# A change to a kernel

A Trainium2 kernel in Tile. Each change is traced through the code before it is run; then its result is given, and at the end why.

## The inputs

From the reference program:

~~~python
D_MODEL = 1024
BATCH = 1
SEQ = 2048
DEPTH = 1
N_MIXERS = 3
HEAD_DIM = 64
N_HEADS = D_MODEL // HEAD_DIM
REL_BUCKETS = 32
REL_MAX_DIST = 2048
Q_BLOCK = 128
LN_EPS = 1e-5
GLA_HEADS = 4
GLA_DK = D_MODEL // 2 // GLA_HEADS
GLA_DV = D_MODEL // GLA_HEADS
GLA_GATE_RANK = 16
GLA_TAU = 16.0
GLA_CHUNK = 64
GLA_IN = 2 * GLA_HEADS * GLA_DK + 2 * GLA_HEADS * GLA_DV + GLA_GATE_RANK
NSA_KV_GROUPS = 4
NSA_Q_PER_KV = N_HEADS // NSA_KV_GROUPS
CMP_LEN = 32
CMP_STRIDE = 16
CMP_HIDDEN = 256
SEL_LEN = 64
SEL_TOP = 16
WIN_LEN = 512
NSA_IN = N_HEADS * HEAD_DIM + 6 * NSA_KV_GROUPS * HEAD_DIM + 3 * N_HEADS
DIL_GROUPS = ((128, 1), (512, 4), (2048, 16))
DIL_IN = len(DIL_GROUPS) * 3 * N_HEADS * HEAD_DIM
D_FF = 2816
CONV_W = 3
DN_ALPHA = (2 * DEPTH) ** 0.25
DN_BETA = (8 * DEPTH) ** -0.25
kernel_name = "hybrid_gla_nsa_dilated_deepnorm"
_drawn_inputs = setup_inputs
def setup_inputs(seed: int = 0) -> dict:
    key = jax.random.key(seed)
    keys = iter(jax.random.split(key, 32))
    def nrm(shape, std):
        return std * jax.random.normal(next(keys), shape, jnp.float32)
    n_a, n_b, n_c = (len(range(m, DEPTH, N_MIXERS)) for m in range(N_MIXERS))
    D = D_MODEL
    hd = N_HEADS * HEAD_DIM
    return {
        'x': nrm((BATCH, SEQ, D), 1.0),
        'c': nrm((BATCH, D), 1.0),
        'rel_table': nrm((REL_BUCKETS, N_HEADS), 0.5),
        'mod_w': nrm((DEPTH, 2, D, 3 * D), 0.5 * D ** -0.5),
        'mod_b': nrm((DEPTH, 2, 3 * D), 0.02),
        'ln_g': 1.0 + nrm((DEPTH, 2, D), 0.02),
        'ln_b': nrm((DEPTH, 2, D), 0.02),
        'gla_w_in': nrm((n_a, D, GLA_IN), D ** -0.5),
        'gla_w_a2': nrm((n_a, GLA_GATE_RANK, GLA_HEADS * GLA_DK), GLA_GATE_RANK ** -0.5),
        'gla_b_a': nrm((n_a, GLA_HEADS * GLA_DK), 0.1),
        'gla_norm_g': 1.0 + nrm((n_a, GLA_DV), 0.02),
        'gla_w_o': nrm((n_a, GLA_HEADS * GLA_DV, D), DN_BETA * (GLA_HEADS * GLA_DV) ** -0.5),
        'nsa_w_in': nrm((n_b, D, NSA_IN), D ** -0.5),
        'nsa_cmp_pe': nrm((n_b, 2, CMP_LEN, HEAD_DIM), 0.1),
        'nsa_cmp_w1': nrm((n_b, 2, CMP_LEN * HEAD_DIM, CMP_HIDDEN), (CMP_LEN * HEAD_DIM) ** -0.5),
        'nsa_cmp_b1': nrm((n_b, 2, CMP_HIDDEN), 0.02),
        'nsa_cmp_w2': nrm((n_b, 2, CMP_HIDDEN, HEAD_DIM), CMP_HIDDEN ** -0.5),
        'nsa_w_o': nrm((n_b, hd, D), DN_BETA * hd ** -0.5),
        'dil_w_in': nrm((n_c, D, DIL_IN), D ** -0.5),
        'dil_w_o': nrm((n_c, hd, D), DN_BETA * hd ** -0.5),
        'ffn_w_up': nrm((DEPTH, D, 2 * D_FF), D ** -0.5),
        'ffn_conv_w': nrm((DEPTH, CONV_W, D_FF), CONV_W ** -0.5),
        'ffn_conv_b': nrm((DEPTH, D_FF), 0.02),
        'ffn_w_down': nrm((DEPTH, D_FF, D), DN_BETA * D_FF ** -0.5),
    }
def setup_inputs(seed=0):
    import zlib
    import numpy as np
    out = dict(_drawn_inputs(seed))
    spreads = {}
    factors = {'gla_b_a': 3.161, 'gla_norm_g': 21.464, 'ffn_conv_b': 8.0}
    for name, (base, spread) in spreads.items():
        noise = np.random.default_rng([zlib.crc32(name.encode()), seed]).standard_normal(out[name].shape)
        drawn = base * np.exp(spread * noise) if base else spread * noise
        out[name] = __import__('jax').numpy.asarray(drawn.astype(out[name].dtype))
    for name, factor in factors.items():
        out[name] = (out[name] * factor).astype(out[name].dtype)
    return out
~~~

## The kernel

This version passes the check below. Parts that the changes do not touch are left out, as marked.

~~~python
from contextlib import ExitStack
import concourse.bass as bass
import concourse.tile as tile
from concourse import mybir
from concourse.masks import make_identity
from concourse._compat import with_exitstack
F32 = mybir.dt.float32
F32R = mybir.dt.float32r
U32 = mybir.dt.uint32
AF = mybir.ActivationFunctionType
ALU = mybir.AluOpType
PSUM = bass.MemoryType.PSUM
DRAM = bass.MemoryType.DRAM
P = 128
D = 1024
S = 2048
KT = D // P
NH = 4
DV = 256
TB = 512
NTB = S // TB
CH = 64
DFF = 2816
NJ = DFF // P
# ... lines 25 to 56 left out
):
    nc = tc.nc
    load = nc.sync.dma_start
    store = nc.sync.dma_start
    const = ctx.enter_context(tc.tile_pool(name="const", bufs=1))
    smp = ctx.enter_context(tc.tile_pool(name="smp", bufs=6))
    rawp = ctx.enter_context(tc.tile_pool(name="rawp", bufs=4))
    hlp = ctx.enter_context(tc.tile_pool(name="hlp", bufs=4))
    t2p = ctx.enter_context(tc.tile_pool(name="t2p", bufs=5))
    zp = ctx.enter_context(tc.tile_pool(name="zp", bufs=4))
    ps = ctx.enter_context(tc.tile_pool(name="ps", bufs=1, space=PSUM))
    dram = ctx.enter_context(tc.tile_pool(name="dram", bufs=1, space=DRAM))
    def order(later, earlier):
        tc.add_manual_dep(later.ins, earlier.ins.name,
                          mybir.DependencyInfo(mybir.DependencyClass.NoSync, mybir.DependencyReason.DATA),
                          reason="issue order")
    def load_later(dst, src):
        order(load(dst, src), stream_loads[-1])
    def psum(tag, bufs=1):
        return ps.tile([P, 512], F32, tag=tag, name="ps_" + tag, bufs=bufs)
    def raw_tile(name="raw"):
        return rawp.tile([P, 1024], F32, tag="raw", name=name)
    def z_tile(name="z"):
        return zp.tile([P, 1024], F32, tag="z", name=name)
# ... lines 81 to 89 left out
    def split(h, l, src, lsrc=None):
        accs["copy"] = nc.scalar.copy(h, src)
        if "last" in accs:
            order(accs["copy"], accs["last"])
        return nc.vector.tensor_tensor(l, src if lsrc is None else lsrc, h.bitcast(F32), op=ALU.subtract)
# ... lines 95 to 98 left out
    stream = []
# ... lines 100 to 105 left out
    accs = {}
    def load_unit():
        src = stream[len(stream_loads)][0]
        raw = src() if callable(src) else raw_tile()
        stream_loads.append(None if callable(src) else load(raw, src))
        loaded.append(raw)
    def issue(n):
        while len(issued) < min(n, len(stream), stop[0]):
# ... lines 114 to 121 left out
            raw = loaded.pop(0)
# ... lines 123 to 163 left out
    cw_sb = const.tile([P, NJ, 3], F32, name="cw_sb")
    cb_sb = const.tile([P, NJ], F32, name="cb_sb")
# ... lines 166 to 174 left out
    wq_d = [dram.tile([P, 2, 1024], F32, name=f"wq_d{n}") for n in range(16)]
# ... lines 176 to 178 left out
    xm1_d = [[dram.tile([P, 1024], F32, name=f"xm1_d{t}_{r}") for r in range(4)] for t in range(NTB)]
# ... lines 180 to 183 left out
    e_d = [[dram.tile([P, 1024], F32, name=f"e_d{t}_{h}") for h in range(NH)] for t in range(NTB)]
    g_d = [[dram.tile([P, 1024], F32, name=f"g_d{t}_{h}") for h in range(NH)] for t in range(NTB)]
    xm2_d = [[dram.tile([P, 2, TB], F32, name=f"xm2_d{t}_{k}") for k in range(4)] for t in range(NTB)]
    G2_d = dram.tile([P, D], F32, name="G2_d")
    def mod_load(t, s, pr, q):
        src = mws[s, 2 * pr:2 * pr + 2, q // 2, :, q % 2 * 512:q % 2 * 512 + 512]
        load(t.rearrange("p (k c) -> p k c", k=2), src.rearrange("k p c -> p k c"))
    def mod_row(raws, dk):
        return raws[dk // 2].rearrange("p (k d c) -> p k d c", k=2, d=2)[:, :, dk % 2]
    def mod_row1(s, pr, raws, after):
        accs[s, pr] = t2p.tile([P, 2, 256], F32, tag="t2", name="macc")
        order(nc.scalar.activation(accs[s, pr], mod_row(raws, 0), AF.Copy, scale=cs[:, 0:1]), after)
    def mod_acc(s):
        return t2p.tile([P, 2, 256], F32, tag="t2", name="macc")
    def mod_cols(s, pr, qs, raws=None, rows=range(KT), seq=None, after=None):
        if raws is None or s == 1:
            raws = {} if raws is None else raws
            for q in qs:
                raws[q] = raw_tile("mraw")
                mod_load(raws[q], s, pr, q)
        for dk in rows:
            if dk // 2 not in qs:
                continue
            wk = mod_row(raws, dk)
            sc = cs[:, dk:dk + 1]
            if dk == 0:
                accs[s, pr] = mod_acc(s)
                i = nc.vector.tensor_scalar(accs[s, pr], wk, sc, None, op0=ALU.mult)
            else:
                acc = accs[s, pr]
                i = nc.vector.scalar_tensor_tensor(acc, wk, sc, acc, op0=ALU.mult, op1=ALU.add)
            if seq is not None:
                seq(i)
            if after is not None:
                order(i, after)
                after = None
            accs["mod"] = i
    def mod_fin(s, pr, pm=None):
        acc = accs.pop((s, pr))
# ... lines 223 to 225 left out
        for c in range(4):
            mm = nc.tensor.matmul(pm[:, c:c + 1], acc[:, c // 2, c % 2 * P:c % 2 * P + P], one,
                                  start=not resumed, stop=True, skip_group_check=resumed)
        return mm, nc.vector.tensor_tensor(md[:, s, 2 * pr:2 * pr + 2], pm[:, 0:4].rearrange("p (k c) -> p k c", k=2),
# ... lines 230 to 238 stand in the diff
        else:
            nc.vector.scalar_tensor_tensor(acc, raw, cs[:, dk:dk + 1], acc, op0=ALU.mult, op1=ALU.add)
    def gate_end(s, gs):
        mb = raw_tile("graw")
        load(mb, mbg[s:s + 1].partition_broadcast(P))
        for hf in range(2):
            pm = psum("w", 4)
            sl = slice(hf * 512, hf * 512 + 512)
            nc.tensor.matmul(pm, ones, gs["acc"][:, sl], start=True, stop=True)
            nc.vector.scalar_tensor_tensor(gs["acc"][:, sl], pm, 1.0, mb[:, sl], op0=ALU.add, op1=ALU.add)
# ... lines 249 to 252 left out
    def x_pre(hf, pr):
        b11, b21, b22, b12 = [(raw_tile if hf == 0 else z_tile)("xp") for _ in range(4)]
# ... lines 255 to 265 left out
    PROD = (0, 1, 5, 4, 6, 3, 2)
    def u_tile(up, name="U"):
        return up.tile([P, 1032], F32, tag="U", name=name, bufs=2)
    def x_stage(up, hf, i):
        raws = []
        for pr in range(2):
            if hf == 0 and i in PROD[:4]:
                r = u_tile(up, "xs")[:, 0:1024]
            else:
                r = z_tile("xs")
# ... lines 276 to 281 left out
    def x_tile(pool, i):
        tag = "xa" if i in PROD[:4] else "xb"
        return pool.tile([P, 2, 1024], F32R, tag=tag, name="xc", bufs=8 if tag == "xa" else 6)
    def x_fill(pool, X, i, raws, tiles=()):
        X[i] = []
        for pr in range(2):
# ... lines 288 to 294 left out
    lo, hi = slice(0, 512), slice(512, 1024)
# ... lines 296 to 299 left out
        return dict(hf=hf, j=j, wu=wu, wg=wg, d2=wh_d[j], d3=ws_d[j])
# ... lines 301 to 322 left out
    def at_unit(u, fn, *a):
        steps.setdefault(u, []).append((fn, a))
# ... lines 325 to 338 left out
    def w_h1(W):
        W["h1"] = hl_tile("h1")
        split(W["h1"][:, 0], W["h1"][:, 1], W["wg"])
# ... lines 342 to 352 left out
    def keep(po, name):
        t = t2p.tile([P, 512], F32, tag="t2", name=name)
        return t, nc.scalar.copy(t, po)
    pad = ctx.enter_context(tc.tile_pool(name="pad", bufs=1, side="right"))
# ... lines 357 to 366 stand in the diff
            return evp.tile([P, 1024], F32, tag="ev", name=name, bufs=4)
        def modulate(r, pr):
            for k in range(2):
                kt = 2 * pr + k
                rk = r[:, k * 512:k * 512 + 512]
                nc.scalar.activation(rk, rk, AF.Identity, bias=md[:, 0, kt, 0:1], scale=md[:, 0, kt, 1:2])
        for n in range(8):
            stream.append((wab[n], None, None, None))
        RAW = {0: 0, 1: 2, 3: 6}
        vraw = {}
        for hf in range(2):
            for i in PROD:
                for u in range(2):
                    src = wab[8 + RAW[i] + u] if i in RAW else wvc_d[i][u]
                    if hf == 0 and i in (0, 1, 5, 4):
                        src = lambda u=u, k={0: 0, 1: 1, 5: 0, 4: 3}[i]: vraw[u][k]
                    stream.append((src, None, None, None))
        V0, R0, V1, R1, B0 = 0, 14, 34, 48, 68
# ... lines 385 to 394 left out
            xr = z_tile("xraw")
# ... lines 396 to 402 left out
        def spin(n, pm, after=None):
            for _ in range(n):
# ... lines 405 to 407 left out
                after = mm
            return after
        def at_decays(u, tb, heads):
            at_unit(u - 2, a3_load, tb)
            at_unit(u, decays, tb, heads)
# ... lines 413 to 420 left out
        mod_cols(0, 0, range(4), start[0][0], [dk for dk in range(KT) if dk not in dict(PE_ROWS)], seq=seq)
# ... lines 422 to 433 left out
        def waw_tile(pool, tag, bufs):
            return pool.tile([P, KT, 128], F32R, tag=tag, name="waw", bufs=bufs)[:, :, 0:96]
        waw_v = waw_d.rearrange("p (k c) -> p k c", k=KT)[:, :, 0:96]
        waw = waw_tile(evp, "h3", 1)
        def make_waw():
            wv = waw.rearrange("p k (r c) -> p k r c", r=3)
            wb = war[:, :, None, :].to_broadcast([P, KT, 3, 16])
            cast = nc.scalar.copy(wv[:, :, :, 0:16], wb)
            order(cast, dve[-1])
            yield cast
            nc.vector.tensor_tensor(wv[:, :, :, 16:32], wb, wv[:, :, :, 0:16].bitcast(F32), op=ALU.subtract)
            store(waw_v, waw.bitcast(F32))
        w2s = smx.tile([96, 512], F32R, name="w2s")
        def make_w2s():
            w2r = t2p.tile([96, 512], F32, tag="t2", name="w2r")
            load(w2r, wa2)
            order(nc.scalar.copy(w2s, w2r), accs["last"])
            nc.vector.tensor_tensor(w2s[64:96], w2r[64:96], w2s[64:96].bitcast(F32), op=ALU.subtract)
        smask = smx.tile([P, TB], F32, name="smask")
        nc.vector.memset(smask, 1.0)
        nc.vector.memset(smask.rearrange("p (c t) -> p c t", t=CH)[:, :, 0:1], 0.0)
        def mod2():
            nc.vector.tensor_tensor(A2, lnc[:, 0], md[:, 1, :, 1], op=ALU.mult)
# ... lines 457 to 463 stand in the diff
        def decays(tb, heads):
            ld = nc.scalar.preload_act_table_set("natural_log_exp_and_others")
            if last_silu:
                order(ld, last_silu[-1])
            if "u3" in accs:
                order(ld, accs["u3"])
            A3 = a3.pop(tb)
            for h in heads:
# ... lines 472 to 474 left out
                az = t2p.tile([P, TB], F32, tag="t2", name="az")
                mn = t2p.tile([P, TB], F32, tag="t2", name="mn")
                nc.scalar.activation(mn, lg, AF.Identity, bias=bah)
                i0 = nc.scalar.activation(az, mn, AF.Abs)
                if h == heads[0]:
                    order(ld, i0)
                nc.vector.tensor_scalar(mn, mn, 0.0, None, op0=ALU.min)
                order(nc.scalar.activation(az, az, AF.Exp, scale=-1.0), ld)
# ... lines 483 to 492 stand in the diff
                    end = kt == KT - 1 and n == len(xs[kt]) - 1
                    nc.tensor.matmul(pa[0:96], w[:, kt], xm[0], start=kt == 0 and n == 0, stop=False)
                    nc.tensor.matmul(pa[0:96], w[:, kt], xm[1], start=False, stop=end)
        def evac_a(pa, tb):
            A3 = t2p.tile([96, TB], F32R, tag="t2", name="A3")
            nc.scalar.copy(A3, pa[0:96])
# ... lines 499 to 505 stand in the diff
            if tb == 2:
                xs = [[X[0][k]] for k in range(4)] + [[X[1][k]] for k in range(4)]
            else:
                xs = [[X[0][k], X[4][k]] for k in range(4)] + [[X[2][k]] for k in range(4)]
            pa = psum("w", 4)
            mm_a(pa, w, xs, range(KT))
# ... lines 512 to 518 stand in the diff
            for k in range(2):
                X[i][2 * pr + k] = t[:, 0, k * 512:k * 512 + 512], t[:, 1, k * 512:k * 512 + 512]
        def s_part(banks, u, xm, lo_last=False):
# ... lines 522 to 542 left out
        def qk_out(tb, h, pq, pk):
            t = raw_tile("qk")
            nc.scalar.copy(t[:, 0:512], pq)
            nc.scalar.copy(t[:, 512:1024], pk)
            store(qk_d[tb][h], t)
        X = [None] * 7
        x1 = []
        def gemm_start():
            banks = [psum("mm", 4) for _ in range(4)]
            pq, pk, pa = psum("w", 4), psum("w", 4), psum("w", 4)
            fw = []
            xm = []
            xt = {}
            def make(pr):
                mm, i = mod_fin(0, pr, pm0 if pr == 0 else None)
                if pr < 2:
                    seq(i)
# ... lines 560 to 566 stand in the diff
                    sl = slice(k * 512, k * 512 + 512)
                    r = start[pr][1][:, sl]
                    b, a = md[:, 0, kt, 0:1], md[:, 0, kt, 1:2]
                    hi = nc.scalar.activation(t[:, 0, sl], r, AF.Identity, bias=b, scale=a)
# ... lines 571 to 573 left out
                    else:
                        rr = r
                        hi = nc.scalar.activation(r, r, AF.Identity, bias=b, scale=a)
                    los.append((t[:, 0, sl], t[:, 1, sl], rr))
                    xm.append((t[:, 0, sl], t[:, 1, sl]))
                if pr == 1:
                    mod_cols(0, 2, range(4), start[2][0], range(1, 4), seq)
                for th, tl, rr in los:
                    lo = nc.vector.tensor_tensor(tl, rr, th.bitcast(F32), op=ALU.subtract)
# ... lines 583 to 588 left out
            hi, lo = make(0)
# ... lines 590 to 597 left out
            hi = next(decay_w)
            next(decay_w, None)
            for pr in range(4):
# ... lines 601 to 630 left out
                if pr < 3:
                    hi, lo = make(pr + 1)
# ... lines 633 to 677 left out
        def t_first(pr):
            b11, b21, b12, b22 = tok(pr)
            add(nc.vector, b11, b12, b11, SUB)
            x_put(X, 4, pr, b11)
            add(nc.vector, b11, b22, b11, SUB)
            x_put(X, 5, pr, b11)
        def t_6(pr):
            b11, b21, b12, b22 = tok(pr)
            add(nc.vector, b12, b22, b12, SUB)
            x_put(X, 6, pr, b12)
        def t_3(pr):
            b11, b21, b12, b22 = tok(pr)
            add(nc.vector, b21, b21, b11, SUB)
            x_put(X, 3, pr, b21)
# ... lines 692 to 698 stand in the diff
        def v_group(hf, X):
            A = [psum("mm", 4) for _ in range(4)]
            C = p1 = u2 = u3 = None
            def ev_half(name):
                two = [ev_tile(name) for _ in range(2)]
                return [two[t // 2][:, t % 2 * 512:t % 2 * 512 + 512] for t in range(4)]
            for i in PROD:
                if i in (1, 4):
                    C = [psum("w", 4) for _ in range(4)]
# ... lines 708 to 743 left out
        def r_load(hf, h):
            W = dict(hf=0, half=hf, j=h, d2=None, d3=None, wu=raw_tile("wu"), wg=raw_tile("wg"))
# ... lines 746 to 748 left out
        def r_gate(p):
            mmk(p["pa"], w_parts(p["W"], 3), p["X"][3], False)
            done_x(p, 3)
        def r_up(p, after=None):
# ... lines 753 to 764 stand in the diff
            a = nc.scalar.activation(p["r1"], p["r1"], AF.Silu)
            if after is not None:
                order(a, after)
# ... lines 768 to 771 left out
        def x_stage1(i):
            raws = []
            for pr in range(2):
                r = z_tile("xs")
                half_k, b = X_AT[i] if i < 4 else (0, 0)
                load(r, xm1_d[2 + b][2 * half_k + pr] if i < 3 else xt1_d[i][pr])
# ... lines 778 to 786 left out
        def r_iter(W, Wn, prev, X, refill):
# ... lines 788 to 791 left out
            pa = p["pa"] = psum("mm", 4)
            prod(0, pa, True)
            p1, _ = keep(pa, "p1")
# ... lines 795 to 802 left out
            p["r0"] = ev_tile("r0")
# ... lines 804 to 819 left out
            prod(6, pa, False)
            u3, u3i = keep(pa, "u3")
            accs["u3"] = u3i
# ... lines 823 to 834 left out
            w_sums1(rw["W"])
            w_h0(rw["W"])
# ... lines 837 to 843 stand in the diff
                Wn = r_load(hf, h + 1) if h + 1 < NH else None
                if h + 1 == NH and XN is not None:
                    nexts.extend(PROD)
                    for _ in range(2):
# ... lines 848 to 853 stand in the diff
        def x_prep(pr):
            b11, b12, b21, b22 = [z_tile("xp") for _ in range(4)]
            for r, tb, p in ((b11, 2, pr), (b12, 3, pr), (b22, 3, pr + 2), (b21, 2, pr + 2)):
                load(r, xT[tb, p])
                modulate(r, p)
                store(xm1_d[tb][p], r)
# ... lines 860 to 863 left out
            store(xt1_d[6][pr], b12)
            sub(b22, b22, b11)
# ... lines 866 to 877 stand in the diff
                         (8, t_2, 0), (9, t_2, 1)):
            at_unit(V0 + k, f, pr)
# ... lines 880 to 912 stand in the diff
        at_unit(R0 + 16, lambda: (stop.__setitem__(0, NS["v1"]), issue(NS["v0"] + 1)))
# ... lines 914 to 939 stand in the diff
        S32 = ab.tile([P, NH, DV], F32, name="S32")
# ... lines 941 to 951 stand in the diff
            nc.gpsimd.tensor_copy(el[:, 0], ev[:, :, 0, CH - 1])
            nc.gpsimd.tensor_copy(el[:, 2], ev[:, :, 1, CH - 1])
            nc.gpsimd.tensor_tensor(el[:, 1], el[:, 0], el[:, 2], op=ALU.mult)
            Q32 = ab.tile([P, 4, 192], F32, tag="Q32", name="Q32")
# ... lines 956 to 960 left out
            Q = ab.tile([P, 2, 4, 192], F32R, tag="Q", name="Q", bufs=2)
            split(Q[:, 0], Q[:, 1], Q32)
            H["Q"] = Q
            KI32 = t2p.tile([P, TB], F32, tag="t2", name="KI32")
            nc.vector.tensor_tensor(KI32, qk[:, 1], E[:, 1], op=ALU.mult)
            KI = zp.tile([P, 2, 512], F32R, tag="z", name="KI")
            split(KI[:, 0], KI[:, 1], KI32)
            kk = KI32.rearrange("p (s c t) -> p s c t", s=4, c=2)
            d = el[:, 1:3].rearrange("p c s -> p s c")[:, :, :, None].to_broadcast([P, 4, 2, CH])
            nc.vector.tensor_tensor(kk, kk, d, op=ALU.mult)
            H["KI"], H["KK"] = KI, KI32
# ... lines 972 to 978 stand in the diff
            H["sr"] = ab.tile([P, 2, 512], F32, tag="sr", name="sr", bufs=2)
            load(H["sr"], r_d[H["tb"]][H["h"]].rearrange("p (s c) -> p s c", s=2))
        def head_a(H):
# ... lines 982 to 984 left out
            KTt = zp.tile([P, 2, 512], F32R, tag="z", name="KTt")
            split(KTt[:, 0], KTt[:, 1], pt)
            H["KT"] = KTt
            KI, Q = H["KI"], H["Q"]
            H["at"] = []
            for g in range(2):
                pa = psum("w", 4)
                pav = pa[:, 0:384].rearrange("p (s c) -> p s c", s=2)
# ... lines 993 to 1003 left out
        def head_b(H):
# ... lines 1005 to 1031 left out
        def head_c(H):
            h, v, Q = H["h"], H["v"], H["Q"]
# ... lines 1034 to 1053 left out
        def head_d(H):
# ... lines 1055 to 1061 left out
        def normalise(z, after=None):
# ... lines 1063 to 1073 left out
        def ln1(tb, t, zs, after=None):
            normalise(zs[t], after)
            store(zn_d[tb * 4 + t], zs[t])
        def ln1_out(tb, zs, prs, by_act=False):
            for pr in prs:
                if zs is None:
                    z = z_tile("zc")
                    for t in range(4):
                        load(z[:, t * 256:t * 256 + 256], zn_d[tb * 4 + t][:, pr * 256:pr * 256 + 256])
                for k in range(2):
# ... lines 1084 to 1088 left out
                    xt = t2p.tile([P, TB], F32, tag="t2", name="xt")
                    if by_act:
                        nc.scalar.activation(xt, pt, AF.Identity, bias=B2[:, kt:kt + 1], scale=A2[:, kt:kt + 1])
# ... lines 1092 to 1109 stand in the diff
            for t in range(4):
                z = z_tile() if tb == NTB - 1 else actp.tile([P, D], F32, tag="zs", name="zs", bufs=4)
                load(z, xrow[tb * 4 + t])
                zs.append(z)
        def q_segment(tb):
            key = "Q", tb
            for ps_ in range(2):
                banks = [psum("mm", 4) for _ in range(4)]
                for u in range(4):
                    s_part(banks, u, operand[key])
# ... lines 1120 to 1124 left out
        def o_segment(tb):
            gated, zs = operand["O", tb], zs_of[tb]
# ... lines 1127 to 1148 left out
        def first_w():
            first["W"] = w_load(0, 0)
            first["x"] = [raw_tile("xs") for pr in range(2)]
            for pr in range(2):
                load(first["x"][pr], xt_d[0][3][pr])
# ... lines 1154 to 1160 stand in the diff
                x_fill(late_up["up"], late_up["X0"], i, x_stage(late_up["up"], 0, i), tiles)
        head = []
        for m in range(16):
# ... lines 1164 to 1189 stand in the diff
        at_unit(B0 + 47, x_pre, 0, 1)
        at_unit(B0 + 49, first_w)
        at_unit(B0 + 53, lambda: (w_sums1(first["W"]), w_h0(first["W"])))
        at_unit(B0 + 54, lambda: (w_sums2(first["W"]), w_h2(first["W"])))
        for kind, tb in SEG:
            (q_segment if kind == "Q" else o_segment)(tb)
        assert not steps, steps
# ... lines 1197 to 1203 stand in the diff
            mm = mmk(po, w_parts(st["W"], i), st["X"][i], first)
            if st["refill"] is not None:
                x_fill(up if i in PROD[:4] else ur, st["refill"], i, ahead_x.pop(0))
                if len(nextx) > 0:
                    ahead_x.append(x_stage(up, 1, nextx.pop(0)))
            return mm
        def hid_tile(name):
            return ur.tile([P, 512], F32, tag="hid", name=name, bufs=6)
        def conv_a(U, b, j):
            ct = hid_tile("ct")
            o = 512 * b
            nc.scalar.activation(ct, U[:, o + 2:o + 514], AF.Identity, bias=cb_sb[:, j:j + 1], scale=cw_sb[:, j, 2:3])
# ... lines 1216 to 1225 left out
        held = []
# ... lines 1227 to 1282 left out
        def prev_end(p, after):
            silu(p["h1"], after)
# ... lines 1285 to 1287 left out
        def x_halves(i):
            X0[i] = []
            for pr in range(2):
                t = x_tile(ur, i)
                half, b = X_AT[i] if i < 4 else (0, 0)
                for k in range(2):
                    r = hid_tile("xs")
                    load(r, xm2_d[b][2 * half + pr][:, k] if i < 3 else xt_d[0][i][pr][:, k * 512:k * 512 + 512])
                    h = t[:, :, k * 512:k * 512 + 512]
                    accs["crit"] = split(h[:, 0], h[:, 1], r)
# ... lines 1298 to 1303 stand in the diff
        prev = None
        for n in range(2 * NJ):
            hf, j = divmod(n, NJ)
            Wn = w_load((n + 1) // NJ, (n + 1) % NJ) if n + 1 < 2 * NJ else None
            if n == NJ - 2:
                for _ in range(2):
                    ahead_x.append(x_stage(up, 1, nextx.pop(0)))
            st = dict(j=j, hf=hf, W=W, X=X0 if hf == 0 else XN, refill=XN if n == NJ - 1 else None)
            pa = st["pa"] = psum("mm", 4)
            prod(st, 0, pa, True)
            p1, _ = keep(pa, "p1")
            if hf == 1 and j % 2 == 1:
                down_fold(j // 2, G2)
# ... lines 1317 to 1323 left out
            U = st["U"] = u_tile(up)
# ... lines 1325 to 1350 left out
            prod(st, 6, pa, False)
            u3, u3i = keep(pa, "u3")
# ... lines 1353 to 1358 left out
            if hf == 1 and j % 2 == 1:
                down_sums(j // 2)
# ... lines 1361 to 1369 stand in the diff
            for f, *a in todo.pop(n, ()):
                f(*a)
# ... lines 1372 to 1379 left out
    def row(i):
        if i < 2:
            r = gp.tile([P, D], F32, tag="G", name="row0") if i == 0 else ur.tile([P, D], F32, tag="h3", name="row1")
# ... lines 1383 to 1420 left out
    acc, acct = {}, {}
    def init_acc(p, b, t):
# ... lines 1423 to 1428 left out
        acc[p, b, t] = a, smp.tile([P, 4], F32, tag="lsm", name="lsm", bufs=15)
# ... lines 1430 to 1470 left out
    INTO = {0: ("A", 0, 0, False), 1: ("C", 0, 0, True), 4: ("C", 1, 1, False), 5: ("A", 0, 1, False),
# ... lines 1472 to 1476 left out
    for p in range(2):
        bank = {"A": [None] * 4, "C": [None] * 4}
        for i in ORDER:
            kind, b, half, whole = INTO[i]
# ... lines 1481 to 1529 left out
def _layout(i):
# ... lines 1531 to 1548 left out
    for hf in range(2):
# ... lines 1550 to 1557 left out
    return dict(
# ... lines 1559 to 1563 left out
        wab=np.stack(units), wr=np.stack(rs), wa=win[:, 3072:3088].reshape(KT, P, 16).transpose(1, 0, 2),
        wa2=np.concatenate([f(i["gla_w_a2"])[0]] * 6, axis=0), ba=f(i["gla_b_a"])[0].reshape(NH, P).T,
        ng=f(i["gla_norm_g"])[0].reshape(2, P).T, wup=np.stack(ups),
        cw=f(i["ffn_conv_w"])[0].reshape(3, NJ, P).transpose(2, 1, 0), cb=f(i["ffn_conv_b"])[0].reshape(NJ, P).T,
# ... lines 1568 to 1586 left out
~~~

## The check

Each version is built for the chip and then run in the instruction-level simulator with its race detector on. The run must end, and the outputs must be finite and agree with the reference within bounds. A version can fail by a data race, a semaphore race, a deadlock, NaN or inf, wrong values, a read of memory that it has not written, or a refusal by the build. The simulator fills memory that was never written with NaN and refuses most reads of bytes that still belong to an earlier tile. Tile gives a tile its slot at its first write; tiles of one tag take their slots in the order in which the code first writes them, while other ready work may be reordered; a deadlock over slots is found when the kernel is built. The race detector takes semaphore waits and drains, with what follows from them, as order. Queue order serves between TensorE's matmuls and transposes, except in the row-tile case below; on another engine it does not order a compute instruction's write after an earlier compute instruction's read, whatever the distance. It also counts as data races, when nothing orders them, two engines on one PSUM bank and 32-partition quadrant, reads included; two matmuls from different row tiles of one tiling mode into one bank and quadrant; and two Pool instructions in which different Q7 cores both read or both write the same 16 partitions, the cores being counted from each operand's start partition. A wait on an engine's compute instruction covers its earlier compute instructions. Most reads of SBUF or PSUM bytes last written under another tensor's name are refused, padding included.

## Change 1, to the kernel above

~~~diff
--- before.py
+++ after.py
@@ -230,9 +230,9 @@
                                            mbs_sb[:, s, 2 * pr:2 * pr + 2], op=ALU.add)
     def gate_step(s, dk, gs):
         if dk == 0:
-            gs["acc"] = gp.tile([P, D], F32, tag="G", name="G1") if s == 0 else z_tile("gacc")
+            gs["acc"] = gp.tile([P, D], F32, tag="G", name="G")
         acc = gs["acc"]
-        raw = raw_tile("graw")
+        raw = z_tile("graw") if s == 0 else raw_tile("graw")
         load(raw, mwg[s, dk])
         if dk == 0:
             nc.vector.tensor_scalar(acc, raw, cs[:, 0:1], None, op0=ALU.mult)
@@ -357,10 +357,13 @@
     eps = pad.tile([P, 56], F32, name="eps")
     gp = ctx.enter_context(tc.tile_pool(name="gp", bufs=1, side="right"))
     if True:
-        actx, evx, xbx, abx = ExitStack(), ExitStack(), ExitStack(), ExitStack()
-        smx = actx.enter_context(tc.tile_pool(name="smx", bufs=1, side="right"))
+        actx, evx, xax, abx = ExitStack(), ExitStack(), ExitStack(), ExitStack()
+        smx = actx.enter_context(tc.tile_pool(name="smx", bufs=1))
+        xap = xax.enter_context(tc.tile_pool(name="xap", bufs=1, reuse_waits="tile"))
         evp = evx.enter_context(tc.tile_pool(name="evp", bufs=1, side="right", reuse_waits="tile"))
-        xbp = xbx.enter_context(tc.tile_pool(name="xbp", bufs=1, reuse_waits="tile"))
+        xbp = evx.enter_context(tc.tile_pool(name="xbp", bufs=1, side="right", reuse_waits="tile"))
+        def xp_tile(i):
+            return x_tile(xap if i in PROD[:4] else xbp, i)
         h3_pool[0] = evp
         xrow = x.rearrange("(t p) d -> t p d", p=P)
         def ev_tile(name):
@@ -457,7 +460,7 @@
             nc.vector.tensor_tensor(B2, lnc[:, 1], md[:, 1, :, 1], op=ALU.mult)
             nc.vector.tensor_tensor(B2, B2, md[:, 1, :, 0], op=ALU.add)
         last_silu, last_exp = [], []
-        a3 = {}
+        a3, edir = {}, {}
         def a3_load(tb):
             a3[tb] = t2p.tile([P, TB], F32R, tag="t2", name="A3")[0:96]
             load(a3[tb].bitcast(F32), a3_d[tb])
@@ -483,10 +486,16 @@
                 nc.scalar.activation(az, az, AF.Ln, bias=1.0)
                 nc.vector.tensor_tensor(mn, mn, az, op=ALU.subtract)
                 nc.vector.tensor_tensor_scan(az, smask, mn, 0.0, op0=ALU.mult, op1=ALU.add)
-                E = raw_tile("E")
-                nc.scalar.activation(E[:, 0:512], az, AF.Exp, scale=1.0 / 16.0)
-                last_exp.append(nc.scalar.activation(E[:, 512:1024], az, AF.Exp, scale=-1.0 / 16.0))
-                store(e_d[tb][h], E)
+                if tb < 2:
+                    E1, E2 = mn, az
+                else:
+                    edir[tb, h] = ab.tile([P, 2, 512], F32, tag="E", name="E")
+                    E1, E2 = edir[tb, h][:, 0], edir[tb, h][:, 1]
+                nc.scalar.activation(E1, az, AF.Exp, scale=1.0 / 16.0)
+                last_exp.append(nc.scalar.activation(E2, az, AF.Exp, scale=-1.0 / 16.0))
+                if tb < 2:
+                    store(e_d[tb][h][:, lo], E1)
+                    store(e_d[tb][h][:, hi], E2)
         def mm_a(pa, w, xs, kts):
             for kt in kts:
                 for n, xm in enumerate(xs[kt]):
@@ -499,7 +508,7 @@
             nc.vector.tensor_tensor(A3[32:64], pa[32:64], A3[32:64].bitcast(F32), op=ALU.subtract)
             store(a3_d[tb], A3.bitcast(F32))
         def waw_load():
-            accs["waw"] = waw_tile(rawp, "raw", 4)
+            accs["waw"] = waw_tile(zp, "z", 4)
             load(accs["waw"].bitcast(F32), waw_v)
         def gate_rows(tb, X):
             w = accs.pop("waw")
@@ -512,7 +521,7 @@
             evac_a(pa, tb)
         def x_put(X, i, pr, raw, t=None):
             if t is None:
-                t = x_tile(xbp, i)
+                t = xp_tile(i)
             if X[i] is None:
                 X[i] = [None] * 4
             split(t[:, 0], t[:, 1], raw)
@@ -560,7 +569,7 @@
                 if pr == 0:
                     spin(SPIN[1], ps_spin, mm)
                     seq(accs["hl"])
-                t = xt[pr] = x_tile(xbp, pr // 2)
+                t = xt[pr] = xp_tile(pr // 2)
                 los = []
                 for k in range(2):
                     kt = 2 * pr + k
@@ -692,7 +701,10 @@
         def t_2(pr):
             x_put(X, 2, pr, tok(pr)[3])
         def v_out(tb, t, c, src):
-            vt = rawp.tile([P, 2, 2, DV], F32R, tag="raw", name="vt")
+            if (tb, c) == (0, 0):
+                vt = rawp.tile([P, 2, 2, DV], F32R, tag="raw", name="vt")
+            else:
+                vt = zp.tile([P, 2, 2, DV], F32R, tag="z", name="vt")
             s2 = src.rearrange("p (n c) -> p n c", n=2)
             split(vt[:, :, 0], vt[:, :, 1], s2)
             store(v_d[tb][t][c], vt.bitcast(F32).rearrange("p n s c -> p (n s c)"))
@@ -753,12 +765,15 @@
             mmk(p["pc"], w_parts(p["W"], 2), p["X"][2], False)
             done_x(p, 2)
             add(nc.vector, p["r1"][:, 0:512], p["pc"], p["u2"])
-            a = nc.scalar.activation(p["r0"][:, 512:1024], p["pa"], AF.Silu)
+            if after is None:
+                nc.scalar.copy(p["r0"][:, 512:1024], p["pa"])
+                a = nc.scalar.activation(p["r0"], p["r0"], AF.Silu)
+            else:
+                a = nc.scalar.activation(p["r0"][:, 512:1024], p["pa"], AF.Silu)
+                nc.scalar.activation(p["r0"][:, 0:512], p["r0"][:, 0:512], AF.Silu)
+                order(a, after)
             if last_exp:
                 order(a, last_exp[-1])
-            if after is not None:
-                order(a, after)
-            nc.scalar.activation(p["r0"][:, 0:512], p["r0"][:, 0:512], AF.Silu)
             tb, h = 2 * p["W"]["half"], p["W"]["j"]
             store(r_d[tb][h], p["r0"])
         def r_end(p, after=None):
@@ -837,7 +852,7 @@
         def r_first2():
             w_sums2(rw["W"])
             w_h2(rw["W"])
-        def r_group(hf, X, XN):
+        def r_group(hf, X, XN, then=None):
             W, prev = rw["W"], None
             w_h3(W)
             for h in range(NH):
@@ -848,6 +863,8 @@
                         x_stage1(nexts.pop(0))
                 prev = r_iter(W, Wn, prev, X, XN if h + 1 == NH else None)
                 W = Wn
+            if then is not None:
+                then()
             r_gate(prev)
             r_up(prev)
             r_end(prev)
@@ -866,12 +883,16 @@
             store(xt1_d[5][pr], b22)
             sub(b21, b21, b22)
             store(xt1_d[3][pr], b21)
-        gs1, gs2 = {}, {}
-        def gate2():
-            gate_end(1, gs2)
-            store(G2_d, gs2["acc"])
-            load(cw_sb, cw)
-            load(cb_sb, cb)
+        gs1 = {}
+        def mods(q):
+            if q >= 8 and q % 4 not in held[q // 4]:
+                held[q // 4][q % 4] = z_tile("mraw")
+                mod_load(held[q // 4][q % 4], 1, q // 4, q % 4)
+            mod_cols(1, q // 4, (q % 4,), held[q // 4])
+        early = {}
+        def get_early(pr):
+            r = early[("Q", 1), pr] = z_tile("xraw")
+            load(r, xm1_d[1][pr])
         stop[0] = NS["v0"]
         gemm_start()
         for k, f, pr in ((0, t_first, 1), (1, v_sums2, 0), (2, t_6, 0), (3, t_6, 1), (4, v_sums2, 1), (5, t_3, 0), (6, t_3, 1),
@@ -880,33 +901,36 @@
         at_unit(V0 + 8, r_first, 0)
         at_unit(V0 + 11, r_first1)
         at_unit(V0 + 12, r_first2)
-        at_unit(V0 + 13, waw_load)
+        at_unit(V0 + 11, waw_load)
         at_unit(R0, gate_rows, 1, X)
-        for h in range(NH):
-            at_decays(R0 + 5 * h + 4, 0, (h,))
+        for u, heads in ((4, (0,)), (9, (1,)), (14, (2, 3))):
+            at_decays(R0 + u, 0, heads)
+            at_decays(R1 + u, 1, heads)
         at_unit(R0 + 3, x_prep, 0)
         at_unit(R0 + 8, x_prep, 1)
         XN1 = [None] * 7
         held = [{} for pr in range(4)]
         load(lnc, lncol)
+        load(cw_sb, cw)
+        load(cb_sb, cb)
         for n in range(16):
             u = V1 + 2 + n if n < 8 else R1 + n - 5
-            at_unit(u, lambda q: mod_cols(1, q // 4, (q % 4,), held[q // 4]), n)
+            at_unit(u, mods, n)
             if n % 4 == 3:
                 at_unit(R1 + 2 if n < 8 else u + 2, mod_fin, 1, n // 4)
         at_unit(R1 + 14, mod2)
         at_unit(V1 + 9, r_first, 1)
         at_unit(V1 + 11, r_first1)
         at_unit(V1 + 12, r_first2)
-        at_unit(V1 + 13, waw_load)
+        at_unit(V1 + 11, waw_load)
         at_unit(R1, gate_rows, 2, XN1)
         at_unit(R1 + 4, waw_load)
         at_unit(R1 + 6, gate_rows, 3, XN1)
         for k in range(8):
             at_unit(R1 + 6 + k, gate_step, 0, k, gs1)
         at_unit(R1 + 17, gate_end, 0, gs1)
-        for h in range(NH):
-            at_decays(R1 + 5 * h + 4, 1, (h,))
+        for pr in range(4):
+            at_unit(R1 + 16, get_early, pr)
         v_group(0, X)
         stop[0] = NS["v0"]
         at_unit(R0 + 14, lambda: (load_unit(), load_unit()))
@@ -914,26 +938,44 @@
         at_unit(R0 + 18, lambda: issue(NS["v0"] + 2))
         r_group(0, X, XN1)
         v_group(1, XN1)
-        for n in range(8):
-            stream.append((wab[16 + n], wq_d[n], None, None))
-        for n in range(8):
-            stream.append((None, None, wq_d[n], None))
+        for _ in range(2):
+            for n in range(8):
+                stream.append((wab[16 + n], None, None, None))
         for n in range(8):
             stream.append((wab[24 + n], wq_d[8 + n], None, lambda n=n: gs1["acc"][:, (n // 4) * 512:(n // 4) * 512 + 512]))
         for n in range(8):
-            stream.append((None, None, wq_d[n], None))
+            stream.append((wab[16 + n], None, None, None))
         for _ in range(3):
             for n in range(8):
                 stream.append((None, None, wq_d[8 + n], None))
         at_unit(R1 + 14, lambda: (load_unit(), load_unit()))
         at_unit(R1 + 16, lambda: (stop.__setitem__(0, 1 << 30), issue(NS["v1"] + 1)))
         at_unit(R1 + 18, lambda: issue(NS["v1"] + 2))
-        r_group(1, XN1, None)
+        operand = {}
+        pools = {}
+        def xg_tile():
+            return pools["act"].tile([P, 2, 1024], F32R, tag="xg", name="xg", bufs=5)
+        def get(key, pr):
+            kind, tb = key
+            t = xg_tile()
+            r = early.pop((key, pr), None)
+            if r is None:
+                r = raw_tile("xraw")
+                load(r, xm1_d[tb][pr] if kind == "Q" else g_d[tb][pr])
+            split(t[:, 0], t[:, 1], r)
+            xs = operand.setdefault(key, [])
+            for k in range(2):
+                xs.append((t[:, 0, k * 512:k * 512 + 512], t[:, 1, k * 512:k * 512 + 512]))
+        def open_act():
+            xax.close()
+            pools["act"] = actx.enter_context(tc.tile_pool(name="actp", bufs=1, reuse_waits="tile"))
+            for pr in range(4):
+                get(("Q", 1), pr)
+        r_group(1, XN1, None, open_act)
         assert pos[0] == B0, pos
-        xbx.close()
         evx.close()
-        ab = abx.enter_context(tc.tile_pool(name="ab", bufs=1, reuse_waits="tile"))
-        actp = actx.enter_context(tc.tile_pool(name="actp", bufs=1, side="right", reuse_waits="tile"))
+        ab = abx.enter_context(tc.tile_pool(name="ab", bufs=1, side="right", reuse_waits="tile"))
+        actp = pools["act"]
         attm = [ab.tile([P, 2, P], F32, name=f"attm{i}") for i in range(2)]
         for t in attm:
             nc.vector.memset(t, 0.0)
@@ -941,11 +983,14 @@
         Shl = [None] * NH
         def head_l(H):
             tb, h = H["tb"], H["h"]
-            H["E"] = ab.tile([P, 2, 512], F32, tag="E", name="E")
-            load(H["E"], e_d[tb][h].rearrange("p (s c) -> p s c", s=2))
+            if tb < 2:
+                H["E"] = ab.tile([P, 2, 512], F32, tag="E", name="E")
+                load(H["E"], e_d[tb][h].rearrange("p (s c) -> p s c", s=2))
             H["qk"] = ab.tile([P, 2, 512], F32, tag="qk", name="qk")
             load(H["qk"], qk_d[tb][h].rearrange("p (s c) -> p s c", s=2))
         def head_s(H):
+            if H["tb"] >= 2:
+                H["E"] = edir.pop((H["tb"], H["h"]))
             E, qk = H["E"], H["qk"]
             el = H["el"] = smp.tile([P, 3, 4], F32, tag="el", name="el", bufs=6)
             ev = E[:, 0].rearrange("p (s c t) -> p s c t", s=4, c=2)
@@ -972,7 +1017,7 @@
         def head_v(H):
             H["v"] = []
             for s in range(4):
-                v = ab.tile([P, 2, DV], F32R, tag="v", name="v", bufs=6)
+                v = ab.tile([P, 2, DV], F32R, tag="v", name="v", bufs=7)
                 load(v.bitcast(F32), v_d[H["tb"]][s][H["h"] // 2].rearrange("p (n s c) -> p n s c", n=2, s=2)[:, H["h"] % 2])
                 H["v"].append(v)
         def head_r(H):
@@ -1092,18 +1137,6 @@
                     else:
                         nc.vector.tensor_scalar(xt, pt, A2[:, kt:kt + 1], B2[:, kt:kt + 1], op0=ALU.mult, op1=ALU.add)
                     store(xm2_d[tb][pr][:, k], xt)
-        operand = {}
-        def xg_tile():
-            return actp.tile([P, 2, 1024], F32R, tag="xg", name="xg", bufs=5)
-        def get(key, pr):
-            kind, tb = key
-            t = xg_tile()
-            r = raw_tile("xraw")
-            load(r, xm1_d[tb][pr] if kind == "Q" else g_d[tb][pr])
-            split(t[:, 0], t[:, 1], r)
-            xs = operand.setdefault(key, [])
-            for k in range(2):
-                xs.append((t[:, 0, k * 512:k * 512 + 512], t[:, 1, k * 512:k * 512 + 512]))
         zs_of = {}
         def load_z(tb):
             zs = zs_of[tb] = []
@@ -1154,7 +1187,7 @@
         late_up = {}
         def part_end():
             abx.close()
-            late_up["up"] = ctx.enter_context(tc.tile_pool(name="up", bufs=1, reuse_waits="tile"))
+            late_up["up"] = ctx.enter_context(tc.tile_pool(name="up", bufs=1, side="right", reuse_waits="tile"))
             late_up["X0"] = [None] * 7
             for i in PROD[:4]:
                 tiles = [x_tile(late_up["up"], i) for pr in range(2)]
@@ -1164,26 +1197,18 @@
             H = dict(tb=m // 4, h=m % 4, last=m // 4 == NTB - 1)
             head.append(H)
             u = B0 + 1 + (11 * m) // 4
-            for k, f in ((-1, head_l), (0, head_s), (1, head_a), (1, head_v), (2, head_b), (3, head_r), (3, head_c), (5, head_d)):
+            if m >= 8:
+                at_decays(u - 1, m // 4, (m % 4,))
+            for k, f in ((-1, head_l), (0, head_s), (2, head_a), (2, head_v), (3, head_b), (4, head_r), (5, head_c), (7, head_d)):
                 at_unit(u + k, f, H)
         SEG = (("Q", 1), ("Q", 2), ("O", 0), ("Q", 3), ("O", 1), ("O", 2), ("O", 3))
         for n, key in enumerate(SEG):
             for pr in range(4):
-                if n == 0:
-                    get(key, pr)
-                else:
-                    at_unit(B0 + 8 * n - 4 + pr, get, key, pr)
+                if n > 0:
+                    at_unit(B0 + 8 * n - 4 + pr + {2: 1, 6: 2}.get(n, 0) * (pr == 3), get, key, pr)
             if key[0] == "O":
                 at_unit(B0 + 8 * n - 1, load_z, key[1])
-        for h in range(NH):
-            at_decays(B0 + 3 + 3 * h, 2, (h,))
-            at_decays(B0 + 15 + 3 * h, 3, (h,))
-        for k in range(8):
-            at_unit(B0 + 8 + k, gate_step, 1, k, gs2)
-        at_unit(B0 + 18, gate2)
-        at_unit(B0 + 25, ln1_out, 0, None, range(0, 2))
-        at_unit(B0 + 26, ln1_out, 0, None, range(2, 4))
-        for tb, u in ((1, 40), (2, 48)):
+        for tb, u in ((0, 24), (1, 40), (2, 48)):
             at_unit(B0 + u + 1, lambda tb: ln1_out(tb, zs_of[tb], range(0, 2)), tb)
             at_unit(B0 + u + 2, lambda tb: ln1_out(tb, zs_of[tb], range(2, 4)), tb)
         at_unit(B0 + 45, x_pre, 0, 0)
@@ -1197,7 +1222,7 @@
         zs_last = zs_of[NTB - 1]
         up, X0, XN = late_up["up"], late_up["X0"], [None] * 7
         actx.close()
-    ur = ctx.enter_context(tc.tile_pool(name="ur", bufs=1, side="right", reuse_waits="tile"))
+    ur = ctx.enter_context(tc.tile_pool(name="ur", bufs=1, reuse_waits="tile"))
     if True:
         h3_pool[0] = ur
         def prod(st, i, po, first):
@@ -1298,6 +1323,7 @@
                     X0[i].append((h[:, 0], h[:, 1]))
         x_halves(6)
         w_h3(W)
+        gs2 = {}
         nextx, ahead_x = list(PROD), []
         todo = {3 + pr: [(ln1_out, NTB - 1, None, (pr,), True)] for pr in range(4)}
         todo |= {9: [(x_pre, 1, 0)], 12: [(x_pre, 1, 1)]}
@@ -1361,9 +1387,11 @@
             hid_late()
             if n == 0:
                 x_halves(2)
-            if n == 2:
-                G2 = gp.tile([P, D], F32, tag="G", name="G2")
-                order(load(G2, G2_d), accs["crit"])
+            if 13 <= n < 21:
+                gate_step(1, n - 13, gs2)
+            if n == 21:
+                gate_end(1, gs2)
+                G2 = gs2["acc"]
             if n < 2:
                 for t in (2 * n, 2 * n + 1):
                     ln1(NTB - 1, t, zs_last, accs["crit"] if n == 0 else st["g1i"])
~~~

### Trace

1. Hunks in order.
- `gate_step`: accumulator always in `gp` tag G; raw in `zp` for s=0.
- Pools: `smx` and `xap` left; `evp` and `xbp` right; `xp_tile` picks the pool.
- `decays`: E goes to `mn`/`az` plus two stores for tb<2, and to an `ab` tile "E" kept in `edir` for tb>=2.
- `waw_load` and most of `v_out` move to `zp`.
- `r_up`: one whole-tile Silu when `after is None`.
- `r_group` gains `then`; `mods`, `get_early` and `open_act` are new.
- Stream: `wab[16+n]` is read three times, with no `wq_d[n]` for n<8.
- Heads: later stages; `v` bufs 7; decays moved next to each head.
- tb 0 takes `ln1_out` from `zs_of[0]`; `up` goes right, `ur` left; G2 is made in the last loop.

2. G slot. G1 is read by the stream lambda of the ("O", 0) units, long before the FFN loop. `gs2["acc"]` is first written at n=13 (dk=0), last accumulated at n=20, and closed by `gate_end` at n=21. The first reader is `down_fold(j // 2, G2)` under `hf == 1 and j % 2 == 1`, n=23 with NJ=22. `G2 = gs2["acc"]` at n=21 precedes it. `row0` takes the same tag after that loop. Each `graw` of `gate_step` is loaded and then read by one vector instruction, so it holds no raw slot for long.

3. Pool stack. Left: smx, xap; `xax.close()` pops xap, then actp opens over it; `actx.close()` pops actp, then smx; `ur` follows. Right: pad, gp, evp, xbp; `evx.close()` pops xbp and evp; ab, then up. Every close is of a top pool. xap is 8 × 8 KiB = 64 KiB; the printed actp tags are xg 5 × 8 and zs 4 × 4, 56 KiB. The sum over both sides is unchanged except 2 KiB for the seventh `v`.

4. Does `open_act` take bytes still needed by the tail of the last gate? It runs before `r_gate(prev)` and `r_up(prev)`, which read `p["X"][3]` and `p["X"][2]`. `PROD[:4]` is 0, 1, 5, 4, so 3 and 2 live in xbp, still open. Earlier matmuls on xap tiles are covered by `reuse_waits="tile"` on actp. `gate_rows(3)` read X[0], X[4], X[2] at R1+6. The lines of `done_x` are left out; nothing printed allocates an "xa" tile from xbp.

5. `mods` for q=8: `held[2][0]` becomes a z tile and is loaded. Then `mod_cols(1, 2, (0,), held[2])` has s == 1, so its first branch assigns `raws[q] = raw_tile("mraw")` and loads again. Is an unloaded tile read? No: `mod_row(raws, dk)` sees the raw tile just loaded. The z tile is written and never read; its release follows its load. This is waste, for q=8 to 15, without effect on values.

6. z slots, 4. waw holds one from V0+11 to R0, from V1+11 to R1, and from R1+4 to R1+6; three remain for `v_out`, whose tiles end at a store. Shape of waw: 8 × 128 × 4 = 4096 bytes, the z size. `get_early` at R1+16 takes all four and holds them until `open_act`. Printed z users after R1+16 in that group: `gate_end` is raw, `gate_step` ends at R1+13, and XN is None so no `x_stage1`. The four loads read `xm1_d[1][pr]`, which the old `get` read too. No cycle appears.

7. `decays` for tb<2: `activation(E1, az)` writes mn, which the scan has read; then `activation(E2, az)` overwrites az in place, after E1's read of it on the same engine. Queue order alone would not serve; Tile tracks the write after read as tile accesses and sets the wait. Both halves of `e_d` are stored, `lo` and `hi` being the outer slices (the `lo`/`hi` in `gemm_start` are local). Heads (2, 3) share A3: one head needs A3, az and mn, and the second head's pair waits only on the first pair's stores. Five t2 slots do not lock from this.

8. `decays` for tb>=2, `a3` popped per head. m=8: u=B0+23, load 20, decays 22. m=9: u=25, load 22, decays 24. At unit 22, m=8's decays was registered first, so it pops before the new load sets the entry. m=12: load 31, decays 33; m=13: load 33, decays 35, again in the right order. m=15: load 39, decays 41, `head_s` at 42 pops `edir`. `a3_d[2]` and `a3_d[3]` were stored at R1 and R1+6. Tag "E" has one slot: decays(9) at 24 follows `head_s(8)` at 23, the printed reader. For m=7 to 8, u is 20, then decays at 22. `ab` is bound before the first such call.

9. Heads shifted. u for m=0..3: 1, 3, 6, 9; `head_d` at 8, 10, 13, 16. Gets of ("O", 0): 12, 13, 14, and 16 for pr=3. At unit 16 the head was registered first. O1: gets 28..31, `head_d` 19, 21, 24, 27. O2: gets 36..39, `head_d` 30, 32, 35, 38. O3: gets 44, 45, 46, 49, `head_d` 41, 43, 46, 49; equal units favour the head. The gate's stream order suggests unit 3 of a segment is the first use of pr=3, units 19 and 51, after 16 and 49.

10. Does `v` lock with 7 slots? With a gap of 2, `head_v(m+1)` is at u+4 and `head_c(m)` at u+5: eight tiles against seven. The eighth load waits for a tile of m, freed by `head_c(m)`, which needs nothing of m+1; `head_b(m+1)` comes later. Other ready work may pass the blocked load, so this stalls only. Q, 2 slots: `head_s(m+2)` is at u+5 at the earliest, beside `head_c(m)` registered first. sr: `head_r(m+2)` at u+9, after `head_d(m)` at u+7.

11. Stream against SEG: Q1, Q2 as `wab[16+n]` twice, O0 as `wab[24+n]` with G1 stored to `wq_d[8+n]`, Q3 as `wab[16+n]`, then three times `wq_d[8+n]`. The order matches, and no reader of `wq_d[0..7]` remains.

12. `ln1_out(0, zs_of[0], ...)` at 25 and 26: O0 occupies 16..23, as O1 occupies 32..39 with 41 and 42. zs is next loaded at 31, so the four tiles are free in time. The removed `G2_d` store has no reader left, and `cw_sb`, `cb_sb` are loaded earlier.

13. `part_end` closes ab, and the last `head_d` moves from B0+47 to B0+49. The line that calls `part_end` is left out, so whether it still follows is open.

14. `r_up` with `after is None`: the copy fills the upper half, the add made the lower half earlier, and one Silu covers both. `order(a, last_exp[-1])` points backwards.

15. Weighing. No printed line gives a fault. The riskiest new access is the write of xg over xap before the last gate product, closed by the pool split on `PROD[:4]` and by `reuse_waits="tile"`. Left open are the caller of `part_end` and slot pressure, which would show as a build refusal or a deadlock. The forecast is a pass.

Verdict before the run: it passes the check (chance of passing: 75 in 100).

### Result

The version passed the check.

## Why change 1 passed

A near version produced NaN or inf:

~~~text
NonfiniteError: g_d3_3_377 has 131072 nan elements, 100%
~~~

From that version to this one (the hunks that bear on the fault; 11 others are left out):

~~~diff
--- before.py
+++ after.py
@@ -1189,13 +1200,11 @@
             if m >= 8:
                 at_decays(u - 1, m // 4, (m % 4,))
-            for k, f in ((-1, head_l), (0, head_s), (2, head_a), (2, head_v), (3, head_b), (4, head_r), (4, head_c), (6, head_d)):
+            for k, f in ((-1, head_l), (0, head_s), (2, head_a), (2, head_v), (3, head_b), (4, head_r), (5, head_c), (7, head_d)):
                 at_unit(u + k, f, H)
         SEG = (("Q", 1), ("Q", 2), ("O", 0), ("Q", 3), ("O", 1), ("O", 2), ("O", 3))
         for n, key in enumerate(SEG):
             for pr in range(4):
-                if n == 0:
-                    get(key, pr)
-                else:
-                    at_unit(B0 + 8 * n - 4 + pr, get, key, pr)
+                if n > 0:
+                    at_unit(B0 + 8 * n - 4 + pr + {2: 1, 6: 2}.get(n, 0) * (pr == 3), get, key, pr)
             if key[0] == "O":
                 at_unit(B0 + 8 * n - 1, load_z, key[1])
~~~

The place most easily broken is the hand-off of the gated heads through `g_d`. `get` loads `g_d[tb][pr]`, and by the near version's diff `head_d` is what that load must follow. Tile orders accesses by the order in which the code writes them, so a load written before its store has nothing to wait for.

For m=15, u is B0 + 1 + 165 // 4 = B0 + 42. In the near version `(6, head_d)` puts the last head at B0 + 48, while `at_unit(B0 + 8 * n - 4 + pr, get, key, pr)` with n=6, pr=3 gives B0 + 47. The load of `g_d[3][3]` was one unit too early. The message names that tile: 131072 = 128 × 1024 elements, all NaN, which is the fill of memory never written.

Here `(7, head_d)` puts the head at B0 + 49, and `{2: 1, 6: 2}.get(n, 0) * (pr == 3)` moves the load to B0 + 49 too. The head was registered first, so its store precedes the load, provided the left-out runner of `steps` keeps list order. For n=2 both fall at B0 + 16. In the kernel before the change, `(5, head_d)` and the unshifted load both fell at B0 + 47. The rule comes from the code and the check's text; the message confirms it.

On a chip. No chip run of this version is shown, and a pass in the simulator leaves that open.

The trace in hindsight. The forecast was right. Step 9 decided it: it set gets 44, 45, 46, 49 against `head_d` 41, 43, 46, 49, and those recount correctly. Step 4 rested on the unseen `done_x`, step 9 on the unseen runner and segment order, step 13 on the unseen caller of `part_end`, and step 14 on the unseen line that makes the lower half of `r0`. The pass settles for the simulator the doubts about that caller and about slot pressure. Step 15 named the xap reuse as riskiest; the near version's run points instead to the `g_d` load of step 9. No second fault was named.

To carry over. When a change delays a pipeline stage that stores to DRAM, recompute the unit of every load of that buffer for the last item of each group, ties included. A load traced before the first store to its buffer reads unwritten memory, because Tile has no earlier write to wait on.
